# A change to a kernel

A Trainium2 kernel in raw Bass. Each change is traced through the code before it is run; then its result is given, and at the end why.

## The inputs

From the reference program:

~~~python
D_MODEL = 1024
BATCH = 1
SEQ = 256
DEPTH = 1
DEC_BATCH = 8
DEC_SEQ = 8
PAST_LEN = 2048
PAGE_SIZE = 128
D_MIX = D_MODEL
CONV_W = D_MIX // 2
CONV_GROUPS = 8
CONV_K = 3
LRU_W = D_MIX - CONV_W
LRU_HEADS = 8
LRU_HEAD_DIM = LRU_W // LRU_HEADS
LRU_CONV_K = 4
LRU_C = 8.0
N_EXPERTS = 32
TOP_K = 4
D_FF = D_MODEL
SWIGLU_LIMIT = 7.0
SWIGLU_ALPHA = 1.702
MOE_BLOCK = 128
LN_EPS = 1e-5
RMS_EPS = 1e-6
DEEPNORM_ALPHA = (2.0 * DEPTH) ** 0.25
DEEPNORM_BETA = (8.0 * DEPTH) ** -0.25
IN_COLS = 3 * CONV_W + 2 * LRU_W
kernel_name = "hybrid_conv_rglru_moe_decoder_step"
~~~

The reference program's inputs, by name, type and shape:

~~~text
x_prompt: float32 [1, 256, 1024]
x_sample: float32 [8, 8, 1024]
state_conv_a: float32 [1, 8, 2, 512]
state_conv_b: float32 [1, 8, 3, 512]
state_lru_h: float32 [1, 8, 512]
w_in: float32 [1, 1024, 2560]
conv_a_w: float32 [1, 3, 512]
conv_b_w: float32 [1, 4, 512]
conv_b_b: float32 [1, 512]
lru_wa: float32 [1, 8, 64, 64]
lru_ba: float32 [1, 512]
lru_wi: float32 [1, 8, 64, 64]
lru_bi: float32 [1, 512]
lru_lambda: float32 [1, 512]
gn_a: float32 [1, 512]
gn_b: float32 [1, 512]
w_out: float32 [1, 1024, 1024]
ln1_g: float32 [1, 1024]
ln1_b: float32 [1, 1024]
router_w: float32 [1, 1024, 32]
router_b: float32 [1, 32]
exp_w_gate: float32 [1, 32, 1024, 1024]
exp_b_gate: float32 [1, 32, 1024]
exp_w_up: float32 [1, 32, 1024, 1024]
exp_b_up: float32 [1, 32, 1024]
exp_w_down: float32 [1, 32, 1024, 1024]
exp_b_down: float32 [1, 32, 1024]
ln2_g: float32 [1, 1024]
ln2_b: float32 [1, 1024]
~~~

## The kernel

This version passes the check below. Parts that the changes do not touch are left out, as marked.

~~~python
import itertools
import math
from contextlib import ExitStack
import concourse.bass as bass
from concourse import mybir
P = 128
D = 1024
CH = D // P
SEQ = 256
NB, DS = 8, 8
T = SEQ + NB * DS
TILES = [(0, 128), (128, 128), (256, 64)]
# ... lines 13 to 19 left out
NE, TOPK = 32, 4
UT = 64
MAXU = NE + T * TOPK // UT
TABW = MAXU + 2
HALF = D // 2
SLOTW = 4 * D
NSLOT = 6
# ... lines 27 to 30 left out
X1_SHARES = (1, 2, 1)
# ... lines 32 to 45 left out
NORM_ORDER = (0, 2, 1)
GI = 4 + 128
BIAS_AFTER = 20
# ... lines 49 to 55 stand in the diff
    ALU, ACT, AX = mybir.AluOpType, mybir.ActivationFunctionType, mybir.AxisListType
    with ExitStack() as ctx:
        def sb(name, shape, dt=fp32):
            return ctx.enter_context(nc.sbuf_tensor(name, shape, dt))
# ... lines 60 to 64 left out
        ln_g = late_pad[:, 3 * D:4 * D]
        xT = sb("xT", [P, CH, T])
        ident = sb("ident", [P, P])
        ones = sb("ones", [P, P])
        ones_bf = sb("ones_bf", [P, P], bf16)
# ... lines 70 to 83 left out
        unit_steps = sb("unit_steps", [P, T // UT - 1])
# ... lines 85 to 88 left out
        ln_b = sb("ln_b", [P, D])
        stats = sb("stats", [P, 3, 12])
        mean_var = sb("mean_var", [P, 3, 2])
        rstd = sb("rstd", [P, 3])
        shift = sb("shift", [P, 3])
        unit_expert = sb("unit_expert", [1, TABW], i32)
        units_through = sb("units_through", [1, NE], i32)
# ... lines 96 to 99 left out
        def carve(parts, *dims):
            n = math.prod(dims)
            v = area[0:parts, at[0]:at[0] + n]
            at[0] += n
            assert at[0] <= AREA, at[0]
            return v if len(dims) == 1 else v.rearrange("p (a b) -> p a b", b=dims[1])
# ... lines 106 to 110 left out
        mult = carve(P, CT, OW)
# ... lines 112 to 135 left out
        down_bias = ln_b[:, 0:HALF]
# ... lines 137 to 141 left out
        top_v = carve(P, 3, 8)
        exps = carve(P, 3, NE)
        gsum = carve(P, 6)
# ... lines 145 to 155 left out
        start_of = carve(P, NE)
        pos = carve(P, 3, NE)
        first_member = carve(P, 3, UT)
        ended = carve(P, NE)
# ... lines 160 to 165 stand in the diff
        rests = [unit_area[:, 0:D], unit_area[:, D:2 * D]]
        xT_flat = xT[:, :, :].rearrange("p c t -> p (c t)")
        mixT_flat = mixT[:, :, :].rearrange("p c t -> p (c t)")
        x_parts = [xT_flat[:, k * HALF:(k + 1) * HALF].bitcast(bf16) for k in range(5)] + \
            [mixT_flat[:, k * HALF:(k + 1) * HALF].bitcast(bf16) for k in range(3)]
        x_rows = mixT_flat[:, 3 * HALF:4 * HALF]
        xTu = mixT_flat[:, 4 * HALF:5 * HALF]
# ... lines 173 to 178 stand in the diff
        S = {n: sem(n) for n in (
            "params_in gatew_in router_in ln1_in ln2_in "
            "ident_ok four_ok consts_ok pads_ok input_bias_ok hist_ok "
            "xt_psum xt_dve xt_act chan_psum chan_ok lam_dve lam_act lam_ok "
            "proj_done xl_ok gl_ok c_ok bank_dve plain_ok xc_ok gates_psum sig_ok gelu_in gelu_t ath_ok one_m mult_ok "
# ... lines 184 to 190 stand in the diff
            "gate_done gate_free up_done up_free sig_done glu_ok hid_ok banks_open "
            "member_ok gathered rows_ok xu_psum xu_ok hu_psum hu_ok y_done y_ok "
# ... lines 193 to 196 left out
        x_in, x1_ok, ln2_ok = ([sem(f"{n}{t}") for t in range(3)] for n in ("x_in", "x1_ok", "ln2_ok"))
        arrived = [sem(f"arrived{c}") for c in range(CH)]
        piece_in = {3: {0: arrived[0], 3: arrived[1]}, 5: {0: arrived[2], 3: arrived[3]}}
        first_pieces_in = [arrived[4], arrived[5]]
# ... lines 201 to 205 left out
        experts = [a["exp_w_gate"][0], a["exp_w_up"][0], a["exp_w_down"][0]]
# ... lines 207 to 216 left out
        def logits(t):
            return bank[LOGIT_BANKS[t]][:, 0:NE + 8 - TOPK]
# ... lines 219 to 225 left out
        def _(sp):
# ... lines 227 to 249 left out
                sp.dma_start(ring[:, s, :], slot_src(s, 0)).then_inc(slot_loaded[s], 16)
            sp.dma_start(router_w[:, :, :], a["router_w"][0].rearrange("(c p) e -> p c e", p=P))\
# ... lines 252 to 257 stand in the diff
            for i, (g, s) in enumerate(IN_GROUPS[3:]):
                sp.wait_ge(S["proj_done"], CT * (i + 1))
# ... lines 260 to 276 left out
            sp.wait_ge(S["states_sb"], 1)
            for name, col, n in (("prompt_conv_a", OUT_PA, 2), ("prompt_conv_b", OUT_PB, 3),
                                 ("prompt_lru_h", OUT_PH, 1),
                                 ("sample_conv_a", OUT_SA, 16), ("sample_conv_b", OUT_SB, 24),
                                 ("sample_lru_h", OUT_SH, 8)):
                dst = a[name][0]
# ... lines 283 to 294 stand in the diff
                else:
                    sp.wait_ge(slot_loaded[0], e * 16 + 16)
# ... lines 297 to 304 stand in the diff
                for _, c, end in pieces:
                    i = FIRST_PIECES.index((s, c, end))
                    sp.wait_ge(S["chunks_used"], used * len(FIRST_PIECES) + i)
                    sp.sem_inc(S["sp_step"], 1)
                    sp.dma_start(ring[:, s, c * D:end * D], slot_src(s, 1)[:, c * D:end * D])\
                        .then_inc(first_pieces_in[s], 16)
# ... lines 311 to 322 stand in the diff
            with sp.Fori(3, LOOP_END, len(pads)) as e:
                for k in range(len(pads)):
                    expert = sp.value_load(expert_at[0:1, bass.ds(e + k, 1)], min_val=0, max_val=NE - 1)
# ... lines 326 to 331 left out
            for e, s in itertools.product((NE - 2, NE - 1), range(NSLOT)):
                if s == 0:
                    used = sp.value_load(units_through[0:1, e - 1:e], min_val=1, max_val=MAXU)
                sp.wait_ge(freed[s], used)
# ... lines 336 to 354 left out
            for t, (t0, n) in enumerate(TILES):
                for h_ in range(2):
                    cols = slice(h_ * HALF, (h_ + 1) * HALF)
# ... lines 358 to 365 left out
        def _(pool):
            g = nc.gpsimd
            step = [0]
            def settle(ins):
                step[0] += 1
                ins.then_inc(S["pool_step"], 1)
                pool.wait_ge(S["pool_step"], step[0])
# ... lines 373 to 389 left out
            g.tensor_scalar(unit_steps[:, :], iota_i[:, 1:T // UT], UT, None, ALU.mult).then_inc(S["consts_ok"], 1)
# ... lines 391 to 426 left out
            put(OUT_PA, 2, cv_pad[:, :, S0 - 2:S0])
            for j in range(CT):
# ... lines 429 to 446 stand in the diff
                used = pool.value_load(units_through[0:1, before], min_val=1, max_val=MAXU)
                freed = (half_used[0], S["gate_done"], half_used[1], S["up_done"], half_used[2], S["y_done"])
                for s in slots:
                    pool.wait_ge(pad_loaded[s], (e - (s < DIRECT)) * 16)
                    pool.wait_ge(freed[s], used)
                    pool.sem_inc(S["pool_step"], 1)
                    if s > slots[0] or s == 0:
                        before_it = (s - 1) % NSLOT
                        pool.wait_ge(slot_loaded[before_it], (e - (s == 0)) * 16 + 16 * (PRIOR[before_it] + 1))
# ... lines 456 to 458 left out
                    g.tensor_copy(ring[:, s, 3 * D:], src(s)[:, 3 * D:]).then_inc(slot_loaded[s], 16)
# ... lines 460 to 467 left out
            for t in range(2):
                for h_ in range(2):
                    cols = slice(h_ * HALF, (h_ + 1) * HALF)
# ... lines 471 to 474 left out
        def _(act):
            s_ = nc.scalar
            step = [0]
            def settle(ins):
                step[0] += 1
                ins.then_inc(S["act_step"], 1)
                act.wait_ge(S["act_step"], step[0])
# ... lines 482 to 514 left out
            def gate_sigmoids(j):
# ... lines 516 to 518 left out
                for odd in range(2):
                    src = slice(64 * (1 - odd), 64 * (1 - odd) + 64)
                    last = s_.activation(drive[64 * odd:64 * odd + 64, j, :], bank[5][src, 0:OW], ACT.Sigmoid,
                                         bias=input_bias[src, j, odd:odd + 1])
                last.then_inc(S["sig_ok"], 1)
            for j in range(CT):
                act.wait_ge(S["proj_done"], 2 * CT + j + 1)
                s_.copy(gate_c[:, j, :], bank[j][:, 0:T]).then_inc(S["c_ok"], 1)
                gate_sigmoids(j)
            act.wait_ge(S["gelu_in"], 1)
            s_.activation(tmp[:, :, 0:T], tmp[:, :, 0:T], ACT.Tanh, scale=GELU_B).then_inc(S["gelu_t"], 1)
# ... lines 530 to 553 left out
            s_.activation(tmp[:, :, 0:T], plain_a[:, :, 0:T], ACT.Square).then_inc(S["squared"], 1)
# ... lines 555 to 557 left out
            def states_copied():
                act.wait_ge(S["states_psum"], 1)
                s_.copy(states_out, bank[2][0:OUTS, :]).then_inc(S["states_sb"], 1)
            def x1t(t, h_, count):
                act.wait_ge(S["x1t_psum"], count)
                s_.copy(xT[:, 4 * h_:4 * h_ + 4, t * P:(t + 1) * P],
                        bank[((2, 3), (4, 5))[t][h_]][:, :].rearrange("p (c n) -> p c n", c=4))\
                    .then_inc(S["x1t_act"], 1)
            def logit_parts(t):
                n = TILES[t][1]
                act.wait_ge(S["part_psum"], NORM_ORDER.index(t) + 1)
                s_.copy(logit_part[:, t, 0:n], bank[LOGIT_BANKS[t]][:, 0:n]).then_inc(S["part_ok"], 1)
            def root(t):
                n = TILES[t][1]
                act.wait_ge(S["var_ok"], NORM_ORDER.index(t) + 1)
                s_.activation(rstd[0:n, t:t + 1], rstd[0:n, t:t + 1], ACT.Sqrt).then_inc(S["rstd_ok"], 1)
            def normed(t, cols):
                n = TILES[t][1]
                act.wait_ge(S["shift_ok"], NORM_ORDER.index(t) + 1)
                s_.activation(x[0:n, t, cols], x[0:n, t, cols], ACT.Identity, bias=shift[0:n, t:t + 1],
                              scale=rstd[0:n, t:t + 1]).then_inc(S["norm_ok"], 1)
            root(0)
            root(2)
            x1t(0, 0, 1)
            x1t(0, 1, 1)
# ... lines 583 to 588 stand in the diff
            root(1)
# ... lines 590 to 598 stand in the diff
            def high_part(t):
                n = TILES[t][1]
                act.wait_ge(x1_ok[t], X1_SHARES[t])
# ... lines 602 to 611 stand in the diff
                act.wait_ge(S["rest_ok"], t + 1)
                s_.copy(x_parts[3 * t + 1], rests[t]).then_inc(S["mid_ok"], 1)
            act.wait_ge(S["rest_ok"], 3)
            s_.copy(x_parts[7][0:UT, :], rests[0][0:UT]).then_inc(S["mid_ok"], 1)
            s_.copy(x_parts[6][UT:P, :], rests[0][0:UT]).then_inc(S["mid_ok"], 1)
            act.wait_ge(S["banks_open"], 1)
            for t in range(2):
                for h_ in range(2):
                    s_.mul(sum_bank(t, h_), x[:, t, h_ * HALF:(h_ + 1) * HALF], ALPHA).then_inc(S["seeded"], 1)
            act.wait_ge(S["gates_T_psum"], 1)
            for g in range(4):
                rows = slice(g * NE, (g + 1) * NE)
                t = g // 2
                if t == 0:
# ... lines 626 to 632 stand in the diff
                s_.activation(sig, bank[0][:, :], ACT.Sigmoid, scale=SWISH).then_inc(S["sig_done"], 1)
                if more_to_come:
                    act.wait_ge(S["gathered"], u + 2)
                    s_.copy(x_rows, bank[3][:, :]).then_inc(S["rows_ok"], 1)
# ... lines 637 to 643 stand in the diff
                        bank[0][:, 0:3 * GI - UT]).then_inc(S["spread_ok"], 1)
                act.wait_ge(S["y_done"], u + 1)
                act.wait_ge(S["gate_slot_ok"], u + 1)
                if not more_to_come:
                    s_.mul(y_last, bank[1][:, :], gate_slot[:, 0:1]).then_inc(S["y_ok"], 1)
                    return
                s_.mul(y_parts[0], bank[1][:, :], gate_slot[:, 0:1]).then_inc(S["y_hi_ok"], 1)
                act.wait_ge(S["y_rest_ok"], u + 1)
                s_.copy(y_parts[1], bank[1][:, :]).then_inc(S["y_mid_ok"], 1)
# ... lines 653 to 655 left out
            for t in range(2):
                act.wait_ge(S["ln2_var"], t + 1)
                s_.activation(rstd[:, t:t + 1], rstd[:, t:t + 1], ACT.Sqrt).then_inc(S["ln2_rstd"], 1)
                act.wait_ge(S["ln2_rstd"], t + 1)
                for h_ in range(2):
                    cols = slice(h_ * HALF, (h_ + 1) * HALF)
                    act.wait_ge(S["ln2_centred"], 2 * t + h_ + 1)
                    s_.mul(result[:, t, cols], result[:, t, cols], rstd[:, t:t + 1]).then_inc(S["ln2_scaled"], 1)
            act.wait_ge(S["ln2_var"], 3)
            for rows in (slice(UT, P), slice(0, UT)):
                s_.activation(rstd[rows, 2:3], rstd[0:UT, 2:3], ACT.Sqrt).then_inc(S["ln2_rstd"], 1)
        @block.vector
        def _(dve):
            v = nc.vector
            step = [0]
            def settle(ins):
                step[0] += 1
                ins.then_inc(S["dve_step"], 1)
                dve.wait_ge(S["dve_step"], step[0])
# ... lines 675 to 697 left out
            v.tensor_scalar(w, q, 1.0, None, ALU.add).then_inc(S["lam_dve"], 1)
# ... lines 699 to 729 left out
            v.tensor_tensor(bias_parts[0:NE], bias_raw[0:NE], bias_parts[0:NE], ALU.subtract)\
                .then_inc(S["bias_split"], 1)
            v.tensor_copy(bias_sel[:, :], four_ident[0:3 * NE, 0:1].to_broadcast([3 * NE, UT])).then_inc(S["sel_ok"], 1)
            arg = tmp[:, :, 0:T]
            dve.wait_ge(S["gl_ok"], CT)
# ... lines 735 to 741 stand in the diff
                    last = v.tensor_tensor(dst[:, part, :], router_w[:, part, :],
                                           chan[:, :, row + h_].unsqueeze(2).to_broadcast([P, 4, NE]), ALU.mult)
            settle(last)
            v.reduce_sum(const_part[:, 0:NE], gained_w.rearrange("p c e -> p e c"), AX.X)
# ... lines 746 to 758 left out
            v.scalar_tensor_tensor(mult, tmp, 1.0, mult, ALU.add, ALU.mult).then_inc(S["one_m"], 1)
# ... lines 760 to 770 left out
            v.tensor_tensor_scan(h, decay.rearrange("p c w -> p (c w)"), drive.rearrange("p c w -> p (c w)"),
                                 0.0, ALU.mult, ALU.add).then_inc(S["h_ok"], 1)
# ... lines 773 to 784 left out
            v.reduce_sum(sq_sum[:, 0, :], sq.rearrange("p c t -> p t c"), AX.X).then_inc(S["sqb_ok"], 1)
# ... lines 786 to 823 left out
            v.reduce_sum(sq_sum[:, 1, :], sq.rearrange("p c t -> p t c"), AX.X).then_inc(S["sqa_ok"], 1)
# ... lines 825 to 845 left out
            def inverse_variance(t, n, s):
                settle(v.bn_aggr(mean_var[0:n, t, :], stats[0:n, t, :].rearrange("p (a b) -> p a b", b=6)))
                settle(v.tensor_scalar(rstd[0:n, t:t + 1], mean_var[0:n, t, 1:2], LN_EPS, None, ALU.add))
                v.reciprocal(rstd[0:n, t:t + 1], rstd[0:n, t:t + 1]).then_inc(S[s], 1)
            def base_logits(t):
                n, i = TILES[t][1], NORM_ORDER.index(t)
                dve.wait_ge(S["rstd_ok"], i + 1)
                v.tensor_scalar(shift[0:n, t:t + 1], mean_var[0:n, t, 0:1], rstd[0:n, t:t + 1], -1.0,
                                ALU.mult, ALU.mult).then_inc(S["shift_ok"], 1)
                dve.wait_ge(S["shift_ok"], i + 1)
                settle(v.scalar_tensor_tensor(logit_base[0:n, t, :], bank[7][0:n, CONST_COL:CONST_COL + NE],
                                              shift[0:n, t:t + 1], logit_offset[0:n], ALU.mult, ALU.add))
            def affine(t, cols):
                settle(v.scalar_tensor_tensor(x[:, t, cols], x[:, t, cols], mean_var[:, t, 0:1], ln_g[:, cols],
                                              ALU.subtract, ALU.mult))
                v.scalar_tensor_tensor(x[:, t, cols], x[:, t, cols], rstd[:, t:t + 1], ln_b[:, cols],
                                       ALU.mult, ALU.add).then_inc(x1_ok[t], 1)
            dve.wait_ge(S["ln1_in"], 32)
            def residual(t):
                n, i = TILES[t][1], NORM_ORDER.index(t)
                dve.wait_ge(S["out_psum"], i + 1)
                dve.wait_ge(S["lru_left"], 3)
# ... lines 868 to 870 left out
            def half_residual(t, h_, done):
                cols = slice(h_ * HALF, (h_ + 1) * HALF)
                dve.wait_ge(S["out_psum"], done)
                v.scalar_tensor_tensor(x[:, t, cols], bank[CONV_BANKS[t][h_]][:, :], rms[:, 3 + t:4 + t], x[:, t, cols],
# ... lines 875 to 922 stand in the diff
                    last = v.tensor_scalar(member[:, t, :], iota_s[:, :], unit_base[:, u], where(t),
                                           ALU.add, ALU.is_equal)
                last.then_inc(S["member_ok"], 1)
            dve.wait_ge(S["rank_psum"], 4)
# ... lines 927 to 936 left out
            v.reduce_sum(expert_col, ended, AX.X).then_inc(S["expert_col_ok"], 1)
# ... lines 938 to 957 left out
            dve.wait_ge(S["expert_psum"], 1)
            v.tensor_scalar(unit_expert[:, :], bank[1][0:1, 0:TABW], float(NE - 1), None, ALU.min)\
                .then_inc(S["tab_ok"], 1)
            dve.wait_ge(S["exp_ok"], 3)
# ... lines 962 to 967 left out
            settle(v.tensor_tensor(gate_rest, gate_of, gate_parts[:, :, :, 0], ALU.subtract))
            settle(v.tensor_copy(gate_parts[:, :, :, 1], gate_rest))
# ... lines 970 to 977 stand in the diff
                v.tensor_tensor(rests[t], x[:, t, :], x_parts[3 * t], ALU.subtract).then_inc(S["rest_ok"], 1)
            dve.wait_ge(S["rest_ok"], 2)
            dve.wait_ge(S["mid_ok"], 1)
            v.tensor_tensor(x_parts[2], rests[0], x_parts[1], ALU.subtract).then_inc(S["parts_ok"], 1)
# ... lines 982 to 987 left out
            v.tensor_tensor(x_parts[5], rests[1], x_parts[4], ALU.subtract).then_inc(S["parts_ok"], 1)
# ... lines 989 to 997 left out
            def unit(u, then=None):
                dve.wait_ge(S["gate_done"], u + 1)
                v.tensor_scalar(bank[0][:, :], bank[0][:, :], LIMIT, None, ALU.min).then_inc(S["gate_free"], 1)
                if then:
                    next_expert, next_unit = then
                    dve.wait_ge(S["gated_ok"], u + 1)
                    members(lambda t: place[:, t, next_expert], next_unit)
                dve.wait_ge(S["sig_done"], u + 1)
                v.tensor_tensor(hid, bank[0][:, :], sig, ALU.mult).then_inc(S["glu_ok"], 1)
                dve.wait_ge(S["up_done"], u + 1)
                v.tensor_scalar(bank[1][:, :], bank[1][:, :], LIMIT, -LIMIT, ALU.min, ALU.max)\
                    .then_inc(S["up_free"], 1)
                dve.wait_ge(S["up_free"], u + 1)
                dve.wait_ge(S["glu_ok"], u + 1)
                v.scalar_tensor_tensor(hid, bank[1][:, :], 1.0, hid, ALU.add, ALU.mult).then_inc(S["hid_ok"], 1)
                dve.wait_ge(S["spread_ok"], u + 1)
                if not then:
                    for t in range(3):
                        last = v.reduce_sum(gate_part[:, t:t + 1], spread_last[:, t * GI:t * GI + 4], AX.X)
                    settle(last)
                    v.reduce_sum(gate_slot[:, :], gate_part[:, :], AX.X).then_inc(S["gate_slot_ok"], 1)
                else:
                    v.reduce_sum(gate_slot[:, :], spread[:, :, 0:4], AX.XY).then_inc(S["gate_slot_ok"], 1)
                    dve.wait_ge(S["gu_bias_used"], u + 1)
                    v.tensor_copy(bias_sel[:, :], four_ident[0:3 * NE, next_expert].to_broadcast([3 * NE, UT]))\
                        .then_inc(S["sel_ok"], 1)
                    dve.wait_ge(S["member_ok"], u + 4)
                    gated_members(member, next_expert)
                    dve.wait_ge(S["y_hi_ok"], u + 1)
                    v.scalar_tensor_tensor(bank[1][:, :], bank[1][:, :], gate_slot[:, 0:1], y_parts[0],
                                           ALU.mult, ALU.subtract).then_inc(S["y_rest_ok"], 1)
                    dve.wait_ge(S["y_mid_ok"], u + 1)
                    v.tensor_tensor(y_parts[2], bank[1][:, :], y_parts[1], ALU.subtract).then_inc(S["y_ok"], 1)
# ... lines 1031 to 1036 left out
            for t in range(2):
# ... lines 1038 to 1040 left out
                for h_ in range(2):
                    cols = slice(h_ * HALF, (h_ + 1) * HALF)
# ... lines 1043 to 1059 left out
        def _(pe):
            mm = nc.tensor.matmul
# ... lines 1062 to 1174 left out
            def x1t(t, chunks, done):
# ... lines 1176 to 1181 left out
                last.then_inc(S["x1t_psum"], 1)
            def router(t, chunks, copied):
                t0, n = TILES[t]
                pe.wait_ge(S["x1t_act"], copied)
# ... lines 1186 to 1190 left out
            def logit_sum(t):
                n = TILES[t][1]
                pe.wait_ge(S["part_ok"], NORM_ORDER.index(t) + 1)
                mm(bank[LOGIT_BANKS[t]][0:n, 0:NE], logit_part[:, t, 0:n], four_ident[:, :], start=True, stop=True)\
                    .then_inc(S["logit_psum"], 1)
            def stay_warm(n, b=6):
                for _ in range(n):
                    mm(bank[b][:, 0:CH * NE], ident[:, :], router_w[:, :, :].rearrange("p c e -> p (c e)"),
                       start=True, stop=True)
            whole, lower, upper = range(CH), range(4), range(4, CH)
# ... lines 1201 to 1206 left out
            router(0, whole, 2).then_inc(S["part_psum"], 1)
            x1t(1, upper, 4)
            logit_sum(0)
            router(2, whole, 3).then_inc(S["part_psum"], 1)
            router(1, lower, 4)
            router(1, upper, 5).then_inc(S["part_psum"], 1)
            logit_sum(2)
            logit_sum(1)
            states_rows()
# ... lines 1216 to 1249 stand in the diff
            members_of(rank_of[1], 0, every, True)
            members_of(rank_of[1], 2, every, False)
            rank_in_tile(rank_of[1], 1, every, False)
            for t, (t0, n) in enumerate(TILES):
# ... lines 1254 to 1261 stand in the diff
                        last = mm(bank[3][side * UT:(side + 1) * UT, :], member[:, k // 3, :],
                                  x_parts[k][:, side * HALF:(side + 1) * HALF], start=k == 0, stop=k == 7,
                                  skip_group_check=True)
                last.then_inc(S["gathered"], 1)
            def transposed(b, src, s):
                for c in range(4):
                    last = nc.tensor.transpose(bank[b][:, c * P:(c + 1) * P],
                                               src.rearrange("p (k c) -> p c k", c=4)[:, c, :], ident[:, :])
# ... lines 1270 to 1296 stand in the diff
                        pe.wait_ge(slot_loaded[2 * m + hf], e * 16 + 16 * (PRIOR[2 * m + hf] + 1))
                    w = slot(2 * m + hf)
# ... lines 1299 to 1304 stand in the diff
                            last = mm(bank[b][side * UT:(side + 1) * UT, :], lhsT,
                                      w[:, c, side * HALF:(side + 1) * HALF],
                                      start=m == 2 and hf == 0 and c == 0, stop=end, skip_group_check=True)
                        if m == 0 and (hf, c + 1) in [(s_, end_) for s_, _, end_ in FIRST_PIECES]:
                            last.then_inc(S["chunks_used"], 1)
                    if hf == 0:
                        last.then_inc(half_used[m], 1)
                        if between:
                            between()
                last.then_inc(S[s], 1)
# ... lines 1315 to 1319 left out
            def gated_biases():
                pe.wait_ge(S["down_bias_in"], 64)
                for g, t, h_ in ((0, 0, 0), (1, 0, 1), (2, 1, 0), (3, 1, 1), (0, 2, 0), (1, 2, 1)):
                    rows = slice(g * NE, (g + 1) * NE)
                    cols = slice(0, P) if t < 2 else slice(P, P + UT)
# ... lines 1325 to 1335 left out
            def last_combine():
                pe.wait_ge(S["spread_ok"], n_last + 1)
                pe.wait_ge(S["y_ok"], n_last + 1)
                for t, (t0, n) in enumerate(TILES):
                    for h_ in range(2):
                        rows = slice(UT * h_, UT * h_ + UT)
# ... lines 1342 to 1354 stand in the diff
                    pe.wait_ge(S["low_zero"], 1)
                    pe.wait_ge(S["member_ok"], u + 4)
                    gather()
                pe.wait_ge(S["hid_ok"], u + 1)
                transposed(1, hid, "hu_psum")
                if more_to_come:
                    pe.wait_ge(S["rows_ok"], u + 2)
                    transposed(3, x_rows, "xu_psum")
                pe.wait_ge(S["glu_ok"], u + 1)
                pe.wait_ge(S["gated_ok"], u + 1)
                for t, (t0, n) in enumerate(TILES):
                    last = mm(bank[0][:, t * GI:t * GI + 4 + n], scatter[0:n, t, :], gate_and_ident[0:n, t, 0:4 + n],
                              start=True, stop=True)
                last.then_inc(S["spread_psum"], 1)
                pe.wait_ge(S["hu_ok"], u + 1)
                product(1, 2, hTu, "y_done", e, pieces=not more_to_come)
            def later_units(first, end):
                with pe.Fori(first, end) as before:
# ... lines 1373 to 1379 stand in the diff
            gated_biases()
            later_units(BIAS_AFTER, n_last - 1)
            e = pe.value_load(unit_expert[0:1, bass.ds(n_last, 1)], min_val=0, max_val=NE - 1)
# ... lines 1383 to 1407 left out
~~~

## The check

Each version is built for the chip and then run in the instruction-level simulator with its race detector on. The run must end, and the outputs must be finite and agree with the reference within bounds. A version can fail by a data race, a semaphore race, a deadlock, NaN or inf, wrong values, a read of memory that it has not written, or a refusal by the build. The simulator fills memory that was never written with NaN and refuses most reads of bytes that still belong to an earlier tile.

## Change 1, to the kernel above

~~~diff
--- before.py
+++ after.py
@@ -49,7 +49,7 @@
 EARLY, LATE, LATER_BY = slice(2, 10), slice(10, 18), 8
 LOOP_END = 28
 DIRECT = 2
-FIRST_PIECES = [(0, 0, 1), (0, 1, 2), (1, 0, 2)]
+FIRST_PIECES = [(s, c, c + 1) for s in range(2) for c in range(3)]
 def hybrid_layer(nc, a):
     fp32, bf16 = mybir.dt.float32, mybir.dt.bfloat16
     i32, u32 = mybir.dt.int32, mybir.dt.uint32
@@ -160,6 +160,8 @@
         expert_col = carve(P, 1)
         first_place = carve(P, 3)
         gate_rest = carve(P, 3, NE)
+        first_steps = carve(1, T // UT - 1)
+        first_more = carve(1, 1)
         hTu, hid, sig, y_most = (unit_area[:, i * HALF:(i + 1) * HALF] for i in range(4))
         spread_last, y_last = y_most[:, 0:3 * GI - UT], sig
         y_parts = [y_most.bitcast(bf16)[:, 0:HALF], y_most.bitcast(bf16)[:, HALF:], y_least]
@@ -173,6 +175,9 @@
         states_out = mixT_flat[0:OUTS, 0:CW]
         bias_raw = mixT_flat[0:3 * NE, 0:2 * D].rearrange("p (m n) -> p m n", m=2)
         chosen = sb("chosen", [P, 3, NE], bf16)
+        first_chosen = sb("first_chosen", [P, 4], bf16)
+        first_norm = sb("first_norm", [P, 2, 8])
+        first_units = sb("first_units", [1, 1], i32)
         expert_at = sb("expert_at", [1, NE], i32)
         gate_part = sb("gate_part", [P, 3])
         bank = [ctx.enter_context(nc.psum_tensor(f"bank{i}", [P, 512], fp32)) for i in range(8)]
@@ -184,7 +189,7 @@
             "x_scaled h_ok sqb_ok rmsb_psum rmsb_in rmsb_ok yb_ok conv_ok gained_ok squared sqa_ok rmsa_psum rmsa_in rmsa_ok "
             "cv_ok states_ok states_psum states_sb states_dma "
             "lru_psum lru_left out_psum resid_ok chunks_used var_ok rstd_ok shift_ok norm_ok "
-            "x1t_psum x1t_act part_psum part_ok logit_psum top_ok exp_ok chosen_ok rank_psum "
+            "x1t_psum x1t_act part_psum part_ok logit_psum top_ok exp_ok chosen_ok first_chosen_ok first_read rank_psum "
             "expert_col_ok expert_psum tab_ok bias_in bias_split gu_bias_used down_bias_in gates_T_psum gates_T_ok "
             "hi_ok rest_ok mid_ok low_zero parts_ok "
             "sel_ok "
@@ -252,6 +257,9 @@
                 .then_inc(S["router_in"], 16)
             sp.dma_start(router_b[:, :], a["router_b"].partition_broadcast(P).rearrange("p o n -> p (o n)"))\
                 .then_inc(S["router_in"], 16)
+            for i, name in enumerate(("ln1_g", "ln1_b")):
+                sp.dma_start(first_norm[:, i, :].rearrange("p (s c) -> p s c", c=4),
+                             a[name][0].rearrange("(s p c) -> p s c", s=2, c=4)).then_inc(S["router_in"], 16)
             for v, name in ((ln_g, "ln1_g"), (ln_b, "ln1_b")):
                 sp.dma_start(v[:, :], a[name].partition_broadcast(P).rearrange("p o n -> p (o n)"))\
                     .then_inc(S["ln1_in"], 16)
@@ -283,12 +291,6 @@
                 if "conv" in name:
                     dst = dst.rearrange("b k c -> (b k) c")
                 sp.dma_start(dst, states_out[col:col + n, :]).then_inc(S["states_dma"], 16)
-            for t in range(3):
-                sp.wait_ge(x1_ok[t], X1_SHARES[t])
-            for g in range(4):
-                h_ = g % 2
-                sp.dma_start(down_bias[g * NE:(g + 1) * NE, :], a["exp_b_down"][0][:, h_ * HALF:(h_ + 1) * HALF])\
-                    .then_inc(S["down_bias_in"], 16)
             def pad_load(s, e, dst, expert):
                 if s < NSLOT - 1:
                     sp.wait_ge(slot_loaded[s + 1], e * 16 + 16 * PRIOR[s + 1])
@@ -297,8 +299,7 @@
                 sp.sem_inc(S["sp_step"], 1)
                 sp.dma_start(dst, slot_src(s, expert)).then_inc(pad_loaded[s], 16)
             sp.wait_ge(S["tab_ok"], 1)
-            used = sp.value_load(units_through[0:1, 0:1], min_val=1, max_val=MAXU)
-            second = sp.value_load(expert_at[0:1, 2:3], min_val=0, max_val=NE - 1)
+            used = sp.value_load(first_units[0:1, 0:1], min_val=1, max_val=MAXU)
             sp.sem_inc(S["chunks_used"], len(FIRST_PIECES) - 1)
             for s, done in ((0, half_used[0]), (1, S["gate_done"])):
                 pieces = [p for p in FIRST_PIECES if p[0] == s]
@@ -311,12 +312,20 @@
                 sp.wait_ge(done, used)
                 sp.sem_inc(S["sp_step"], 1)
                 sp.dma_start(ring[:, s, end * D:], slot_src(s, 1)[:, end * D:]).then_inc(first_pieces_in[s], 16)
-            sp.wait_ge(first_pieces_in[0], 64)
+            for t in range(3):
+                sp.wait_ge(x1_ok[t], X1_SHARES[t])
+            for g in range(4):
+                h_ = g % 2
+                sp.dma_start(down_bias[g * NE:(g + 1) * NE, :], a["exp_b_down"][0][:, h_ * HALF:(h_ + 1) * HALF])\
+                    .then_inc(S["down_bias_in"], 16)
+            sp.wait_ge(first_pieces_in[0], 80)
             sp.sem_inc(slot_loaded[0], 16)
+            sp.wait_ge(S["tab_ok"], 2)
+            second = sp.value_load(expert_at[0:1, 2:3], min_val=0, max_val=NE - 1)
             sp.wait_ge(S["seeded"], 6)
             sp.wait_ge(S["parts_ok"], 3)
             sp.dma_start(pad_of(2, 0), slot_src(0, second)).then_inc(pad_loaded[0], 16)
-            sp.wait_ge(first_pieces_in[1], 48)
+            sp.wait_ge(first_pieces_in[1], 80)
             sp.sem_inc(slot_loaded[1], 16)
             for s in range(1, NSLOT):
                 pad_load(s, 2, pad_of(2, s), second)
@@ -429,18 +438,19 @@
                 last = put_samples(j, OUT_SA, 2, cv_pad[:, j, samples], SEG - 2)
             last.then_inc(S["states_ok"], 1)
             pool.wait_ge(S["ln1_in"], 32)
-            pool.wait_ge(S["norm_ok"], 1)
+            pool.wait_ge(S["first_read"], 1)
+            settle(g.tensor_tensor(x[:, 0, :], x[:, 0, :], ln_g[:, :], ALU.mult))
+            g.tensor_tensor(x[:, 0, :], x[:, 0, :], ln_b[:, :], ALU.add).then_inc(x1_ok[0], 1)
             pool.wait_ge(x1_ok[0], 1)
+            pool.wait_ge(S["gathered"], 1)
+            settle(g.tensor_tensor(x[:, 1, 0:HALF], x[:, 1, 0:HALF], ln_g[:, 0:HALF], ALU.mult))
+            g.tensor_tensor(x[:, 1, 0:HALF], x[:, 1, 0:HALF], ln_b[:, 0:HALF], ALU.add).then_inc(x1_ok[1], 1)
             settle(g.tensor_tensor(x[0:UT, 2, :], x[0:UT, 2, :], ln_g[0:UT, :], ALU.mult))
             g.tensor_tensor(x[0:UT, 2, :], x[0:UT, 2, :], ln_b[0:UT, :], ALU.add).then_inc(x1_ok[2], 1)
             pool.wait_ge(x1_ok[2], 1)
-            pool.wait_ge(S["norm_ok"], 2)
-            settle(g.tensor_tensor(x[:, 1, 0:HALF], x[:, 1, 0:HALF], ln_g[:, 0:HALF], ALU.mult))
-            g.tensor_tensor(x[:, 1, 0:HALF], x[:, 1, 0:HALF], ln_b[:, 0:HALF], ALU.add).then_inc(x1_ok[1], 1)
-            pool.wait_ge(x1_ok[1], 2)
             pool.wait_ge(S["out_psum"], 4)
             g.memset(x_parts[7][UT:P, :], 0.0).then_inc(S["low_zero"], 1)
-            pool.wait_ge(S["tab_ok"], 1)
+            pool.wait_ge(S["tab_ok"], 2)
             pool.wait_ge(S["parts_ok"], 3)
             pool.wait_ge(S["low_zero"], 1)
             def move_pads(e, before, src, slots=range(NSLOT)):
@@ -583,6 +593,7 @@
             act.wait_ge(S["x1t_psum"], 2)
             s_.copy(xT[:, :, 2 * P:T], bank[0][:, :].rearrange("p (c n) -> p c n", c=CH)).then_inc(S["x1t_act"], 1)
             normed(2, slice(0, D))
+            normed(0, slice(0, D))
             x1t(1, 0, 3)
             logit_parts(0)
             x1t(1, 1, 4)
@@ -590,9 +601,19 @@
             logit_parts(2)
             logit_parts(1)
             normed(1, slice(0, HALF))
+            normed(1, slice(HALF, D))
+            states_copied()
+            act.wait_ge(S["gathered"], 1)
+            s_.copy(x_rows, bank[7][:, :]).then_inc(S["rows_ok"], 1)
+            act.wait_ge(S["router_in"], 64)
+            for side in range(2):
+                for c in range(4):
+                    at_c = slice(c * P + side * UT, c * P + side * UT + UT)
+                    act.wait_ge(S["xu_psum"], c + 1)
+                    s_.activation(xTu[:, at_c], bank[5][:, at_c], ACT.Identity,
+                                  bias=first_norm[:, 1, 4 * side + c:4 * side + c + 1],
+                                  scale=first_norm[:, 0, 4 * side + c:4 * side + c + 1]).then_inc(S["xu_ok"], 1)
             for i, t in enumerate(NORM_ORDER):
-                if i == 2:
-                    states_copied()
                 act.wait_ge(S["top_ok"], i + 1)
                 s_.activation(exps[:, t, :], logits(t)[:, 0:NE], ACT.Exp, bias=gsum[:, t:t + 1])\
                     .then_inc(S["exp_ok"], 1)
@@ -602,10 +623,6 @@
                 s_.copy(x_parts[3 * t][0:n, :], x[0:n, t, :]).then_inc(S["hi_ok"], 1)
             act.wait_ge(S["out_psum"], 4)
             high_part(0)
-            act.wait_ge(S["gathered"], 1)
-            s_.copy(x_rows, bank[7][:, :]).then_inc(S["rows_ok"], 1)
-            act.wait_ge(S["xu_psum"], 1)
-            s_.copy(xTu, bank[3][:, :]).then_inc(S["xu_ok"], 1)
             high_part(1)
             high_part(2)
             for t in range(2):
@@ -626,7 +643,7 @@
                     s_.copy(gates_T[rows, P:], bank[3][0:NE, 2 * P:T])
                 last = s_.copy(gates_T[rows, 0:P], bank[3][0:NE, t * P:(t + 1) * P])
             last.then_inc(S["gates_T_ok"], 1)
-            act.wait_ge(S["tab_ok"], 1)
+            act.wait_ge(S["tab_ok"], 2)
             n_last = act.value_load(last_unit[0:1, 0:1], min_val=NE - 1, max_val=MAXU - 1)
             def unit(u, more_to_come):
                 act.wait_ge(S["gate_free"], u + 1)
@@ -637,7 +654,7 @@
                 act.wait_ge(S["hu_psum"], u + 1)
                 s_.copy(hTu, bank[1][:, :]).then_inc(S["hu_ok"], 1)
                 if more_to_come:
-                    act.wait_ge(S["xu_psum"], u + 2)
+                    act.wait_ge(S["xu_psum"], u + 5)
                     s_.copy(xTu, bank[3][:, :]).then_inc(S["xu_ok"], 1)
                 act.wait_ge(S["spread_psum"], u + 1)
                 s_.copy(spread.rearrange("p t n -> p (t n)")[:, 0:3 * GI - UT] if more_to_come else spread_last,
@@ -735,7 +752,7 @@
             settle(v.tensor_tensor(arg, gl, gl, ALU.mult))
             settle(v.tensor_scalar(arg, arg, GELU_A, 1.0, ALU.mult, ALU.add))
             v.tensor_tensor(arg, arg, gl, ALU.mult).then_inc(S["gelu_in"], 1)
-            dve.wait_ge(S["router_in"], 32)
+            dve.wait_ge(S["router_in"], 64)
             for dst, row in ((gained_w, ROW_LG), (shifted_w, ROW_LB)):
                 for h_ in range(2):
                     part = slice(4 * h_, 4 * h_ + 4)
@@ -875,48 +892,56 @@
                                        ALU.mult, ALU.add).then_inc(S["resid_ok"], 1)
                 dve.wait_ge(S["resid_ok"], done)
                 settle(v.bn_stats(stats[:, t, 6 * h_:6 * h_ + 6], x[:, t, cols]))
-            def best_experts(t):
+            def first_choice(t):
                 n, i = TILES[t][1], NORM_ORDER.index(t)
                 dve.wait_ge(S["logit_psum"], i + 1)
                 settle(v.scalar_tensor_tensor(logits(t)[0:n, 0:NE], logits(t)[0:n, 0:NE], rstd[0:n, t:t + 1],
                                               logit_base[0:n, t, :], ALU.mult, ALU.add))
                 if n < P:
                     settle(v.tensor_copy(logits(t)[n:P, 0:NE], logits(t)[0:n, 0:NE]))
+                settle(v.max(top_v[:, t, :], logits(t)[:, 0:NE]))
+                v.tensor_tensor(first_chosen[:, t:t + 1], logits(t)[:, 0:1], top_v[:, t, TOPK - 1:TOPK], ALU.is_ge)\
+                    .then_inc(S["first_chosen_ok"], 1)
+            def best_experts(t):
+                dve.wait_ge(S["first_chosen_ok"], 3)
+                v.tensor_scalar(gsum[:, t:t + 1], top_v[:, t, 0:1], -1.0, None, ALU.mult).then_inc(S["top_ok"], 1)
                 v.memset(logits(t)[:, NE:], BELOW)
-                settle(v.max(top_v[:, t, :], logits(t)[:, 0:NE]))
                 settle(v.memset(top_v[:, t, TOPK:], BELOW))
                 settle(v.match_replace(replaced[:, t, :], top_v[:, t, :], logits(t), TAKEN))
                 v.tensor_tensor(chosen[:, t, :], logits(t)[:, 0:NE], replaced[:, t, 0:NE], ALU.not_equal)\
                     .then_inc(S["chosen_ok"], 1)
-                v.tensor_scalar(gsum[:, t:t + 1], top_v[:, t, 0:1], -1.0, None, ALU.mult).then_inc(S["top_ok"], 1)
             residual(0)
             settle(v.memset(ends[:, 0:1], 0.0))
             residual(2)
             half_residual(1, 0, 3)
             base_logits(0)
             base_logits(2)
-            dve.wait_ge(S["x1t_psum"], 1)
-            affine(0, slice(0, D))
             place_of_row = bank[0][:, 0:UT]
             dve.wait_ge(S["x1t_act"], 3)
             v.tensor_scalar(place_of_row, iota_s[:, :], 1.0, None, ALU.add)
             half_residual(1, 1, 4)
             inverse_variance(1, P, "var_ok")
             def first_members(t, rank_at):
-                settle(v.scalar_tensor_tensor(first_place[:, t:t + 1], rank_at, 1.0, chosen[:, t, 0:1], ALU.add, ALU.mult))
+                settle(v.scalar_tensor_tensor(first_place[:, t:t + 1], rank_at, 1.0, first_chosen[:, t:t + 1], ALU.add, ALU.mult))
                 v.tensor_scalar(first_member[:, t, :], place_of_row, first_place[:, t:t + 1], None,
                                 ALU.is_equal).then_inc(S["member_ok"], 1)
             rank = bank[6][:, 0:3 * NE].rearrange("p (t e) -> p t e", e=NE)
-            best_experts(0)
+            first_choice(0)
             base_logits(1)
-            best_experts(2)
+            first_choice(2)
             dve.wait_ge(S["rank_psum"], 1)
             first_members(0, bank[5][:, 0:1])
-            best_experts(1)
+            first_choice(1)
             dve.wait_ge(S["rank_psum"], 2)
             first_members(2, bank[6][:, 0:1])
             dve.wait_ge(S["rank_psum"], 3)
             first_members(1, bank[5][:, 1:2])
+            settle(v.tensor_scalar(first_steps, unit_steps[0:1, :], bank[6][0:1, 1:2], None, ALU.is_lt))
+            settle(v.reduce_sum(first_more, first_steps, AX.X))
+            v.tensor_scalar(first_units[:, :], first_more, 1.0, None, ALU.add).then_inc(S["tab_ok"], 1)
+            for t in NORM_ORDER:
+                best_experts(t)
+            dve.wait_ge(S["gathered"], 1)
             affine(1, slice(HALF, D))
             def members(where, u):
                 for t in range(3):
@@ -970,8 +995,7 @@
             settle(v.tensor_tensor(gate_parts[:, :, :, 2], gate_rest, gate_parts[:, :, :, 1], ALU.subtract))
             dve.wait_ge(S["member_ok"], 3)
             gated_members(first_member, slice(0, 1))
-            dve.wait_ge(S["tab_ok"], 1)
-            dve.wait_ge(S["gathered"], 1)
+            dve.wait_ge(S["tab_ok"], 2)
             dve.wait_ge(S["gated_ok"], 1)
             for t in range(2):
                 dve.wait_ge(S["hi_ok"], t + 1)
@@ -1216,34 +1240,48 @@
             def rank_in_tile(out, t, experts, alone):
                 n = TILES[t][1]
                 before_it = earlier_bf[:, :] if t < 2 else earlier_twice[:, :, :].rearrange("p a n -> p (a n)")
-                return mm(out, before_it, chosen[0:n, t, experts], start=alone, stop=True)
-            def members_of(out, t, experts, first):
+                return mm(out, before_it, experts(t)[0:n], start=alone, stop=True)
+            def members_of(out, t, experts, first, last=False):
                 n = TILES[t][1]
-                return mm(out, ones_bf[0:n, :], chosen[0:n, t, experts], start=first, stop=False)
+                return mm(out, ones_bf[0:n, :], experts(t)[0:n], start=first, stop=last)
             def first_gather(t):
                 n = TILES[t][1]
-                pe.wait_ge(x1_ok[t], X1_SHARES[t])
+                pe.wait_ge(S["norm_ok"], {2: 1, 0: 2, 1: 4}[t])
                 for side in range(2):
                     last = mm(bank[7][side * UT:(side + 1) * UT, :], first_member[0:n, t, :],
                               x[0:n, t, side * HALF:(side + 1) * HALF], start=t == 0, stop=t == 1,
                               skip_group_check=True)
                 return last
-            one, every = slice(0, 1), slice(0, NE)
+            def one(t):
+                return first_chosen[:, t:t + 1]
+            def every(t):
+                return chosen[:, t, :]
             rank_of = [bank[6][:, t * NE:(t + 1) * NE] for t in range(3)]
-            stay_warm(2, 5)
-            pe.wait_ge(S["chosen_ok"], 1)
+            pe.wait_ge(S["first_chosen_ok"], 1)
             rank_in_tile(bank[5][:, 0:1], 0, one, True).then_inc(S["rank_psum"], 1)
-            pe.wait_ge(S["chosen_ok"], 2)
+            pe.wait_ge(S["first_chosen_ok"], 2)
             members_of(bank[6][:, 0:1], 0, one, True)
             rank_in_tile(bank[6][:, 0:1], 2, one, False).then_inc(S["rank_psum"], 1)
             pe.wait_ge(S["member_ok"], 1)
-            first_gather(0)
-            pe.wait_ge(S["chosen_ok"], 3)
+            first_gather(0).then_inc(S["first_read"], 1)
+            pe.wait_ge(S["first_chosen_ok"], 3)
             members_of(bank[5][:, 1:2], 0, one, True)
             members_of(bank[5][:, 1:2], 2, one, False)
-            rank_in_tile(bank[5][:, 1:2], 1, one, False).then_inc(S["rank_psum"], 1)
+            rank_in_tile(bank[5][:, 1:2], 1, one, False)
+            members_of(bank[6][:, 1:2], 0, one, True)
+            members_of(bank[6][:, 1:2], 2, one, False)
+            members_of(bank[6][:, 1:2], 1, one, False, True).then_inc(S["rank_psum"], 1)
             pe.wait_ge(S["member_ok"], 2)
             first_gather(2)
+            pe.wait_ge(S["member_ok"], 3)
+            first_gather(1).then_inc(S["gathered"], 1)
+            pe.wait_ge(S["rows_ok"], 1)
+            for c in range(4):
+                nc.tensor.transpose(bank[5][:, c * P:(c + 1) * P],
+                                    x_rows.rearrange("p (k c) -> p c k", c=4)[:, c, :], ident[:, :])\
+                    .then_inc(S["xu_psum"], 1)
+            pe.wait_ge(S["chosen_ok"], 3)
+            pe.wait_ge(S["tab_ok"], 1)
             rank_in_tile(rank_of[0], 0, every, True)
             members_of(rank_of[2], 0, every, True)
             rank_in_tile(rank_of[2], 2, every, False)
@@ -1254,8 +1292,6 @@
                 last = mm(bank[6][:, 3 * NE:4 * NE], ones_bf[0:n, :], chosen[0:n, t, :],
                           start=t == 0, stop=t == 2)
             last.then_inc(S["rank_psum"], 1)
-            pe.wait_ge(S["member_ok"], 3)
-            first_gather(1).then_inc(S["gathered"], 1)
             def gather():
                 for k in range(8):
                     for side in range(2):
@@ -1270,27 +1306,21 @@
                 last.then_inc(S[s], 1)
             def open_bank(b):
                 return mm(bank[b][:, :], ones_bf[0:3 * NE, :], bias_parts[:, 0, 0:HALF], start=True, stop=True)
-            pe.wait_ge(S["bias_split"], 1)
-            open_bank(5)
-            pe.wait_ge(S["states_sb"], 1)
-            open_bank(2)
-            pe.wait_ge(S["exp_ok"], 2)
-            pe.wait_ge(S["rows_ok"], 1)
-            transposed(3, x_rows, "xu_psum")
-            pe.wait_ge(S["exp_ok"], 3)
-            open_bank(4)
-            pe.wait_ge(S["expert_col_ok"], 1)
-            mm(bank[1][0:1, 0:TABW], expert_col[0:TABW, :], ident[0:TABW, 0:TABW], start=True, stop=True)\
-                .then_inc(S["expert_psum"], 1)
+            def expert_row():
+                pe.wait_ge(S["exp_ok"], 3)
+                pe.wait_ge(S["expert_col_ok"], 1)
+                mm(bank[1][0:1, 0:TABW], expert_col[0:TABW, :], ident[0:TABW, 0:TABW], start=True, stop=True)\
+                    .then_inc(S["expert_psum"], 1)
             def gates_transposed():
-                pe.wait_ge(S["tab_ok"], 1)
-                open_bank(7)
+                pe.wait_ge(S["states_sb"], 1)
+                for b in (5, 2, 4, 7):
+                    open_bank(b)
                 open_bank(6).then_inc(S["banks_open"], 1)
                 pe.wait_ge(S["gated_ok"], 1)
                 for t, (t0, n) in enumerate(TILES):
                     last = nc.tensor.transpose(bank[3][0:NE, t0:t0 + n], gate_of[0:n, t, :], ident[0:n, 0:n])
                 last.then_inc(S["gates_T_psum"], 1)
-            def product(b, m, left, s, e, between=None, pieces=False):
+            def product(b, m, left, s, e, between=None, pieces=False, first=False):
                 for hf in range(2):
                     by_piece = pieces and 2 * m + hf in piece_in
                     if not by_piece:
@@ -1299,6 +1329,8 @@
                     for c in range(4):
                         if by_piece and c in piece_in[2 * m + hf]:
                             pe.wait_ge(piece_in[2 * m + hf][c], 32)
+                        if first:
+                            pe.wait_ge(S["xu_ok"], 4 * hf + c + 1)
                         lhsT = left[:, c * P + hf * UT:c * P + hf * UT + UT]
                         end = hf == 1 and c == 3
                         for side in range(2):
@@ -1342,13 +1374,16 @@
                         last = mm(sum_bank(t, h_), spread_last[rows, t * GI + 4:t * GI + 4 + n], y_last[rows, :],
                                   start=False, stop=True, skip_group_check=True)
                     last.then_inc(S["combined"], 1)
-            def unit(u, e, results=None, more_to_come=True):
+            def unit(u, e, results=None, more_to_come=True, up_results=None):
                 pe.wait_ge(S["sel_ok"], u + 1)
                 biased(0, 0)
-                pe.wait_ge(S["xu_ok"], u + 1)
-                product(0, 0, xTu, "gate_done", e, between=results)
+                if not up_results:
+                    pe.wait_ge(S["xu_ok"], u + 8)
+                product(0, 0, xTu, "gate_done", e, between=results, first=bool(up_results))
+                if up_results:
+                    pe.wait_ge(S["tab_ok"], 2)
                 biased(1, 1).then_inc(S["gu_bias_used"], 1)
-                product(1, 1, xTu, "up_done", e, pieces=not more_to_come)
+                product(1, 1, xTu, "up_done", e, between=up_results, pieces=not more_to_come)
                 if more_to_come:
                     pe.wait_ge(S["gates_T_ok"], 1)
                     pe.wait_ge(S["parts_ok"], 3)
@@ -1373,7 +1408,8 @@
                     e = pe.value_load(unit_expert[0:1, bass.ds(before + 1, 1)], min_val=0, max_val=NE - 1)
                     pe.wait_ge(S["spread_ok"], before + 1)
                     unit(before + 1, e, lambda: combine(before))
-            unit(0, 0, gates_transposed)
+            pe.wait_ge(S["bias_split"], 1)
+            unit(0, 0, expert_row, up_results=gates_transposed)
             n_last = pe.value_load(last_unit[0:1, 0:1], min_val=NE - 1, max_val=MAXU - 1)
             pe.wait_ge(S["seeded"], 6)
             later_units(0, BIAS_AFTER)
~~~

### Trace

1. The diff, in order.
 - `FIRST_PIECES` becomes six one-chunk pieces; it touches `chunks_used` and `first_pieces_in`.
 - New buffers: `first_steps`, `first_more`, `first_chosen`, `first_norm`, `first_units`. New semaphores: `first_chosen_ok`, `first_read`.
 - SP: two DMAs into `first_norm` on `router_in`. The `down_bias` loads move later, `used` comes from `first_units`, and `second` waits `tab_ok` 2.
 - Pool: gain and bias of `x[:, 0]` move here from DVE. Its work on tiles 1 and 2 waits `gathered`.
 - ACT: adds `normed(0)` and `normed(1, slice(HALF, D))`, moves `states_copied`, and makes `xTu` in eight pieces from bank 5 with gain and bias.
 - DVE: `first_choice` splits from `best_experts`; `affine(0)` goes; `tab_ok` now has two increments; `affine(1, slice(HALF, D))` waits `gathered`.
 - PE: first gather on `norm_ok`, a count in `bank[6][:, 1:2]`, transposes into bank 5, and `expert_row` and `gates_transposed` inside unit 0.

2. Pieces. Slot 0 used to issue two pieces plus a remainder, 48, against a wait of 64, so 16 come from elsewhere; slot 1 had 32 against 48, again 16. Now each slot has three pieces and a remainder, 64, plus 16 gives 80, as both new waits say. For `chunks_used`, SP adds 5 and each unit adds 6. The last unit's piece i brings it to 5 + 6(used−1) + i + 1 = 6·used + i, the value waited for. Closed for i = 0, 2 and 5.

3. `first_norm`. Its DMAs bring `router_in` from 32 to 64, and both the DVE and ACT waits say 64. `x_rows` holds channel 512·side + col; `"p (k c) -> p c k"` puts col = 4k + c on partition k. The DMA `"(s p c) -> p s c"` puts channel 512s + 4p + c at index 4s + c. ACT uses `4 * side + c`. The mapping agrees.

4. `xu_psum` and `xu_ok`. Four transposes give `xu_psum` 4, and unit 0's later transpose gives 5, matching `u + 5` at u = 0. ACT gives eight `xu_ok`, side-major; `product` waits `4 * hf + c + 1` and reads `c*P + hf*UT`, the same piece. Unit 1 waits 9, reached by the copy in unit 0. Counts close.

5. Can unit 0 deadlock? Between the gate halves PE waits `exp_ok` 3 and `expert_col_ok`. ACT reaches the exps after eight `xu_ok`, needing only the PE transposes before unit 0. DVE needs `rank_psum` 4, issued before unit 0, and `gathered`, also earlier. `tab_ok` 2 needs `expert_psum`, which PE gives before its wait. `gated_ok` 1 and `states_sb` depend on nothing later in PE. SP holds back `down_bias`, but its reader `gated_biases` runs after `later_units(0, BIAS_AFTER)`. No cycle is visible.

6. Tile 0 of x. ACT's order is `normed(2)`, `normed(0)`, then two for tile 1, so `norm_ok` is 1, 2, 3, 4. `first_gather` waits `{2: 1, 0: 2, 1: 4}`. The raw-x transposes of tile 0 finish before `normed(0)`, since ACT waited `x1t_psum` 1 and 2. Pool overwrites `x[:, 0]` only after `first_read`, on the last matmul of the gather. The Trainium skill's TensorE page says matmuls complete in program order, so that one increment covers both sides. Closed. Pool then applies gain and bias to a normalised tile: right values.

7. Tile 1 of x. Old form: ACT normalised columns 0:512 and Pool applied gain and bias there; DVE's `affine` did the whole job on raw columns 512:1024. New form: ACT also runs `normed(1, slice(HALF, D))`, and PE gathers from the normalised rows after `norm_ok` 4. DVE then runs `dve.wait_ge(S["gathered"], 1)` and `affine(1, slice(HALF, D))`. Is `affine` now only gain and bias? Its body is untouched by any hunk: `x[:, t, cols], mean_var[:, t, 0:1], ln_g[:, cols], ALU.subtract, ALU.mult`, then `rstd[:, t:t + 1], ln_b[:, cols], ALU.mult, ALU.add`.

8. So columns 512:1024 of tokens 128 to 255 become ((z − mean)·g)·rstd + b, where z = (x − mean)·rstd already. Does anything reset `mean_var[:, 1]` or `rstd[:, 1]` in between? The printed DVE order after `inverse_variance(1, P, "var_ok")` has no such write, and `first_choice(1)` needs that same `rstd`. The second normalisation is harmless only with mean 0 and rstd 1, which nothing arranges: x is a residual sum before its norm. The result is finite and wrong, ordered on every schedule by `gathered`. It reaches the output through `high_part(1)` and through the ACT seeds `s_.mul(sum_bank(t, h_), x[:, t, ...], ALPHA)`. The final norm cannot undo it, since only half of each row is rescaled.

9. PSUM banks. ACT reads `bank[5][:, at_c]` after `xu_psum` c + 1 while PE may still write the next chunks of bank 5. `members_of(bank[6][:, 1:2], ...)` is not ordered after DVE's read of `bank[6][:, 0:1]` in `first_members(2, ...)`, since PE waits `member_ok` 2 only later. In `best_experts`, `top_ok` now comes before the memset and `match_replace` on the logits bank that ACT's Exp reads. All are disjoint columns, or reads of the same bytes. The Trainium skill's PSUM page says different engines in one bank and quadrant collide even at disjoint columns. So a bank conflict is a real rival forecast, if the detector looks at whole banks rather than bytes.

10. Byte-level hazards nearby. `rank_of` overwrites bank 6 columns 0 and 1 after `tab_ok` 1, which DVE gives after both reads. The transposes overwrite bank 5 columns 0 and 1 after `rows_ok`, which follows `gathered` and so `member_ok` 3. `open_bank(5)` comes after `xu_ok` 8, and `open_bank(4)` after `exp_ok` 3. `down_bias` overwrites `ln_b` after all shares of `x1_ok`, which are still (1, 2, 1). `first_units` is written before `tab_ok` 1. These close.

11. Weighing. The semaphore counts and byte orders close, and no deadlock shows. The double normalisation of half of tile 1 is certain on every schedule and gives finite, wrong outputs. The same-bank accesses of step 9 come earlier in the run, but they stop it only if they are counted as conflicts without shared bytes. The forecast is wrong values, with a bank conflict second.

Verdict before the run: it gives wrong values (chance of passing: 3 in 100).

### Result

The version failed with a data race.

~~~text
PsumBankConflict: PSUM bank conflict (core 0): PE WRITE(bank6) and the earlier DVE READ(bank6) both use PSUM bank 6, partitions 0-31, and nothing orders them: the earlier instruction is DVE instruction #171 and engine PE is only synchronized with DVE instructions through #170.
Prior Instruction I-1876 : DVE TensorScalarPtr wait:S[rank_psum]>=2 out=[dt.float32@unit_area_set+1662:[[2048, 128], [1, 1]]] in=[dt.float32@bank6_set:[[512, 128], [1, 1]], 1, dt.bfloat16@first_chosen_set+2:[[4, 128], [1, 1]]] op0=AluOpType.add reverse0=False op1=AluOpType.mult reverse1=False apply_transpose=False is_tensor_scalar_addr=False is_scalar_tensor_tensor=True is_tensor_tensor_scan=False negate_second_output=False  update:S[dve_step]++1
Current Instruction I-2543 :  PE Matmult out=[dt.float32@bank6_set+1:[[512, 128], [1, 1]]] in=[dt.bfloat16@first_chosen_set:[[4, 128], [1, 1]], dt.bfloat16@ones_bf_set:[[128, 128], [1, 128]]] start_tensor_calc=True stop_tensor_calc=False tile_size=(128, 128) tile_position=(0, 0) 
~~~

## Trying a fix

Step 9 found it: I-2543 writes column 1 of `bank6`; I-1876, DVE #171, reads column 0, and PE has seen only #170. `member_ok` 2 must precede that write. Its other two bank overlaps, and step 7's second normalisation in `affine`, need mending too.

~~~diff
--- before.py
+++ after.py
@@ -610,5 +610,5 @@
                 for c in range(4):
                     at_c = slice(c * P + side * UT, c * P + side * UT + UT)
-                    act.wait_ge(S["xu_psum"], c + 1)
+                    act.wait_ge(S["xu_psum"], 4)
                     s_.activation(xTu[:, at_c], bank[5][:, at_c], ACT.Identity,
                                   bias=first_norm[:, 1, 4 * side + c:4 * side + c + 1],
@@ -874,8 +874,6 @@
                                               shift[0:n, t:t + 1], logit_offset[0:n], ALU.mult, ALU.add))
             def affine(t, cols):
-                settle(v.scalar_tensor_tensor(x[:, t, cols], x[:, t, cols], mean_var[:, t, 0:1], ln_g[:, cols],
-                                              ALU.subtract, ALU.mult))
-                v.scalar_tensor_tensor(x[:, t, cols], x[:, t, cols], rstd[:, t:t + 1], ln_b[:, cols],
-                                       ALU.mult, ALU.add).then_inc(x1_ok[t], 1)
+                settle(v.tensor_tensor(x[:, t, cols], x[:, t, cols], ln_g[:, cols], ALU.mult))
+                v.tensor_tensor(x[:, t, cols], x[:, t, cols], ln_b[:, cols], ALU.add).then_inc(x1_ok[t], 1)
             dve.wait_ge(S["ln1_in"], 32)
             def residual(t):
@@ -905,5 +903,4 @@
             def best_experts(t):
                 dve.wait_ge(S["first_chosen_ok"], 3)
-                v.tensor_scalar(gsum[:, t:t + 1], top_v[:, t, 0:1], -1.0, None, ALU.mult).then_inc(S["top_ok"], 1)
                 v.memset(logits(t)[:, NE:], BELOW)
                 settle(v.memset(top_v[:, t, TOPK:], BELOW))
@@ -911,4 +908,5 @@
                 v.tensor_tensor(chosen[:, t, :], logits(t)[:, 0:NE], replaced[:, t, 0:NE], ALU.not_equal)\
                     .then_inc(S["chosen_ok"], 1)
+                v.tensor_scalar(gsum[:, t:t + 1], top_v[:, t, 0:1], -1.0, None, ALU.mult).then_inc(S["top_ok"], 1)
             residual(0)
             settle(v.memset(ends[:, 0:1], 0.0))
@@ -1269,8 +1267,8 @@
             members_of(bank[5][:, 1:2], 2, one, False)
             rank_in_tile(bank[5][:, 1:2], 1, one, False)
+            pe.wait_ge(S["member_ok"], 2)
             members_of(bank[6][:, 1:2], 0, one, True)
             members_of(bank[6][:, 1:2], 2, one, False)
             members_of(bank[6][:, 1:2], 1, one, False, True).then_inc(S["rank_psum"], 1)
-            pe.wait_ge(S["member_ok"], 2)
             first_gather(2)
             pe.wait_ge(S["member_ok"], 3)
~~~

DVE gives `member_ok` 2 after `rank_psum` 2 and before it waits for 3, so the moved wait cannot deadlock. ACT reads bank 5 only after all four transposes, and Exp starts after DVE's last use of the logits bank. `affine` now applies gain and bias alone; `x1_ok` counts stay. The remaining risk is an ordering that rests on left-out lines, such as those around `rest_ok` and `gates_T_ok`. Chance of passing: 77 in 100.

The patched version passed the check.

The run passed, so with `member_ok` 2 awaited before the count, the reported conflict is gone; the patched version was not run on a chip. The patch cures the fault and keeps the change, except that `top_ok` is back after `chosen_ok`, where it stood before the change, and that ACT's pieces no longer start before all four transposes. The count's matmuls now wait for a DVE read, ACT's pieces for all four transposes, and Exp for the rest of `best_experts`. No run tested the `xu_psum`, `top_ok` or `affine` hunk alone.

## Why change 1 failed

The rule comes from the PSUM page of the Trainium skill: two engines must be kept apart by bank and quadrant, not by column. Before the change PE's next write to that bank was `rank_of[0]`, issued after the `member_ok` wait that stands before `first_gather(2)`, and that wait protected the same read. A run on a chip can fail too if the two accesses overlap in time: the page gives error 1004 and wrong data for the read.

The trace in hindsight. Step 11 chose wrongly. Step 9 had found the very pair, with the missing wait and the rule for disjoint columns. Step 11 then left open whether the accesses are "counted as conflicts without shared bytes", though the check's own list names data races and the PSUM page gives the bank rule. It had also noted that they come earlier in the run, so a counted bank conflict would end the run before any wrong value could be compared; the bank conflict should have led.

The double normalisation of steps 7 and 8 is a real second fault by the code, but no run shows it. In the patched version `affine` only multiplies by `ln_g` and adds `ln_b`.

The other two places of step 9 are mended there as well: ACT waits `xu_psum` 4 before its pieces, and the `top_ok` increment follows the last access of the logits bank in `best_experts`. No run shows that they would have been reported.

To carry over. When a change adds a matmul into a PSUM bank and quadrant that another engine still reads or writes, find the PE wait that covers that access before the matmul, even if the columns are disjoint, and count a missing one as a race.
